# A change to a kernel

A Trainium2 kernel in Tile for eight cores. Each change is traced through the code before it is run; then its result is given, and at the end why.

## The inputs

From the reference program:

~~~python
D_MODEL = 1024
BATCH = 1
SEQ = 1024
DEPTH = 1
D_PLE = 256
RWKV_WIDTH = D_MODEL // 2
HEAD_SIZE = 64
N_HEADS = RWKV_WIDTH // HEAD_SIZE
POOL_WIDTH = D_MODEL - RWKV_WIDTH
POOL_WINDOWS = (2, 4, 8, 16)
N_POOL_GROUPS = len(POOL_WINDOWS)
POOL_GROUP = POOL_WIDTH // N_POOL_GROUPS
DECAY_LORA = 64
AAA_LORA = 64
GATE_LORA = 128
RWKV_SPLITS = (RWKV_WIDTH, 2 * RWKV_WIDTH, 3 * RWKV_WIDTH, 3 * RWKV_WIDTH + DECAY_LORA, 3 * RWKV_WIDTH + DECAY_LORA + AAA_LORA)
RWKV_IN = 3 * RWKV_WIDTH + DECAY_LORA + AAA_LORA + GATE_LORA
IN_WIDTH = RWKV_IN + POOL_WIDTH
D_FF = -(-8 * D_MODEL // (3 * 256)) * 256
ALPHA = (2.0 * DEPTH) ** 0.25
BETA = (8.0 * DEPTH) ** -0.25
LN_EPS = 1e-5
GN_EPS = 1e-5 * HEAD_SIZE
kernel_name = 'hybrid_rwkv7_pool_deepnorm'
~~~

The reference program's inputs, by name, type and shape, before any split over the cores:

~~~text
x: bfloat16 [1, 1024, 1024]
p: bfloat16 [1, 1, 1024, 256]
ln_in_g: bfloat16 [1024]
ln_in_b: bfloat16 [1024]
w_in: bfloat16 [1, 1024, 2304]
mu_shift: bfloat16 [1, 1792]
w0: bfloat16 [1, 512]
wl_up: bfloat16 [1, 64, 512]
a0: bfloat16 [1, 512]
al_up: bfloat16 [1, 64, 512]
gl_up: bfloat16 [1, 128, 512]
k_k: bfloat16 [1, 512]
k_a: bfloat16 [1, 512]
r_k: bfloat16 [1, 8, 64]
lnx_g: bfloat16 [1, 512]
lnx_b: bfloat16 [1, 512]
pool_w: bfloat16 [1, 4, 128, 128]
pool_scale: bfloat16 [1, 512]
w_out: bfloat16 [1, 1024, 1024]
ln1_g: bfloat16 [1, 1024]
ln1_b: bfloat16 [1, 1024]
ffn_gate: bfloat16 [1, 1024, 2816]
ffn_up: bfloat16 [1, 1024, 2816]
ffn_down: bfloat16 [1, 2816, 1024]
pl_proj: bfloat16 [1, 256, 1024]
pl_gate: bfloat16 [1, 1024, 1024]
ln2_g: bfloat16 [1, 1024]
ln2_b: bfloat16 [1, 1024]
~~~

## The kernel

This version passes the check below. Parts that the changes do not touch are left out, as marked.

~~~python
import ml_dtypes
import numpy as np
import concourse.bass as bass
from concourse import mybir
from concourse.kernels.custom_comms.mesh import tile_mesh_alltoall_device
from concourse.libnrt import PhysicalAddress, get_dma_mask_from_physical, logical_to_physical_core_id
from contextlib import ExitStack
AF = mybir.ActivationFunctionType
OP = mybir.AluOpType
BF = mybir.dt.bfloat16
F32 = mybir.dt.float32
ALL = ("core_a", "core_b", "hbm")
GROUPS = [list(range(8))]
CDEC = float(np.exp(-0.5))
ALPHA = float(2.0 ** 0.25)
LN_EPS = 1e-5
GN_EPS = 1e-5 * 64
NFF = 22
LEVELS = (2, 4, 8, 16, 32)
WIDE = ("ident", "rst", "up_s", "up_i", "cen", "ones")
HALF = ("id64", "us64", "u1", "l2", "l4", "l8", "l16", "l32")
KO = (0, 4, 1, 5, 2, 6, 3, 7)
# ... lines 23 to 43 left out
    def upper(b):
        return ((s // (2 * b)) == (t // (2 * b))) & ((t // b) % 2 == 1) & ((s // b) % 2 == 0)
# ... lines 46 to 71 left out
def kernel(tc, ins, outs):
    nc = tc.nc
    out = outs[0]
    V, A, G, PE, SP = nc.vector, nc.scalar, nc.gpsimd, nc.tensor, nc.sync
# ... lines 76 to 79 left out
    NT = tab.shape[1]
# ... lines 81 to 84 left out
    def cm(h, j):
        return (j // 2) * 4 + h * 2 + (j % 2)
    with ExitStack() as top:
# ... lines 88 to 92 left out
        masks = cp.tile([128, NT], BF, name="masks")
        wz = cp.tile([128, 512], BF, name="wz")
        V.memset(wz[:], 0.5)
        def warm(n, t):
            for _ in range(n):
                PE.matmul(t, lhsT=wz[:, 0:128], rhs=wz[:, 0:t.shape[-1]], start=True, stop=True)
        def mk(n):
            if n in WIDE:
                o = WIDE.index(n) * 128
                return masks[:, o:o + 128]
            o = len(WIDE) * 128 + HALF.index(n) * 64
            return masks[:, o:o + 64]
        ident = mk("ident")
        A.preload_act_table_set("natural_log_exp_and_others")
        xo = f1.tile([128, 1024], BF, name="xo")
        SP.dma_start(out=xo[:, 0:512], in_=ins["x"][0, :, 0:512])
        A.dma_start(out=xo[:, 512:1024], in_=ins["x"][0, :, 512:1024])
        vrA = f1.tile([18, 128], BF, name="vrA")
# ... lines 111 to 115 left out
        wsl = f1.tile([128, 8, 448], BF, name="wsl")
# ... lines 117 to 121 left out
        mub = f1.tile([128, 1, 64], BF, name="mub")
        for i_, o_ in ((0, 512),):
            SP.dma_start(out=mub[:, i_, :], in_=ins["mu_shift"][0:1, bass.ds(pid * 64 + o_, 64)].to_broadcast([128, 64]))
        wsh = f1.tile([128, 1, 8, 64], BF, name="wsh")
        vrB = f1.tile([10, 128], BF, name="vrB")
        vrC = fa.tile([20, 128], BF, name="vrC")
        def dup(r, n):
            return vrB[r:r + n, :].rearrange("j (h c) -> j h c", h=2)
        wal = cp.tile([128, 64], BF, name="wal")
# ... lines 131 to 142 left out
        glt = cp.tile([128, 64], BF, name="glt")
        lgx = cp.tile([128, 64], BF, name="lgx")
        lbx = cp.tile([128, 64], BF, name="lbx")
        bandt = cp.tile([128, 4, 128], BF, name="bandt")
        edget = cp.tile([128, 2, 4, 16], BF, name="edget")
        vecA = cp.tile([128, 18], F32, name="vecA")
        derl = cp.tile([128, 2], F32, name="derl")
        vec = cp.tile([128, 30], F32, name="vec")
        der = cp.tile([128, 16], F32, name="der")
        ybT = cp.tile([128, 4, 128], BF, name="ybT")
        ycat = cp.tile([128, 8, 64], BF, name="ycat")
        ysend = cp.tile([128, 8, 64], BF, name="ysend")
        pin = cp.tile([128, 256], BF, name="pin")
        plp = cp.tile([128, 2, 1024], BF, name="plp")
        hTo = cp.tile([128, 8, 130], BF, name="hTo")
        G.memset(hTo[:, :, 0:2], 0.0)
        hTa = cp.tile([128, 8, 128], BF, name="hTa")
        zs = cp.tile([128, 3, 2, 256], BF, name="zs")
        lgg = cp.tile([128, 8, 64], BF, name="lgg")
        bvg = cp.tile([128, 8, 64], BF, name="bvg")
        epsg = cp.tile([128, 1], F32, name="epsg")
        V.memset(epsg[:], GN_EPS)
        epsl = cp.tile([128, 1], F32, name="epsl")
        V.memset(epsl[:], LN_EPS)
        ln15 = cp.tile([128, 1], F32, name="ln15")
        V.memset(ln15[:], 15.0 * float(np.log(2.0)))
        rst = fa.tile([128, 4, 128], BF, name="rst")
        G.tensor_copy(out=rst[:], in_=mk("rst").unsqueeze(1).to_broadcast([128, 4, 128]))
        def ln_stats(halves, pool, tagp):
            st = pool.tile([128, 2, 6], F32, name=tagp + "st")
            mv = pool.tile([128, 2], F32, name=tagp + "mv")
            rs = pool.tile([128, 1], F32, name=tagp + "rs")
            nb = pool.tile([128, 1], F32, name=tagp + "nb")
            for q in range(2):
                V.bn_stats(out=st[:, q, :], in_=halves[q])
            V.bn_aggr(out=mv[:], in_=st[:])
            A.activation(rs[:], mv[:, 1:2], AF.Ln, bias=epsl[:])
            A.activation(rs[:], rs[:], AF.Exp, scale=-0.5)
            V.scalar_tensor_tensor(out=nb[:], in0=mv[:, 0:1], scalar=-1.0, in1=rs[:], op0=OP.mult, op1=OP.mult)
            return rs, nb
# ... lines 183 to 197 left out
        hTe = [f1.tile([128, 8, 4, 130], BF, name="hTe%d" % i) for i in range(2)]
        lsend = f1.tile([128, 2, 130], BF, name="lsend")
        lg = fa.tile([128, 8, 2, 130], BF, name="lg")
        pm = top.enter_context(tc.psum_pool(name="pm", bufs=1))
        def bank(shape, dt=F32, nm="b"):
            return pm.tile(shape, dt, name=nm, tag="ps", bufs=6)
        def bank2(shape, dt=F32, nm="c"):
            return pm.tile(shape, dt, name=nm, tag="psq", bufs=2)
        UN = {"k": (256, 8), "r": (320, 7), "v": (384, 9)}
        zp = {n: bank([128, 2, 256], F32, "z" + n) for n in UN}
        ACTE, PEE, DVEE = mybir.EngineType.Activation, mybir.EngineType.PE, mybir.EngineType.DVE
        zwarm = zp["v"][:].rearrange("p a b -> p (a b)")
        with tc.manual_schedule(engines={ACTE, PEE, DVEE}):
# ... lines 211 to 215 left out
            xh = f1.tile([128, 1024], BF, name="xh")
# ... lines 217 to 225 left out
            t1l = f1.tile([128, 2, 128], F32, name="t1l")
# ... lines 227 to 237 left out
            def vrows(r_, n_, o_):
                vps = bank2([128, 32], BF, "vps2")
                PE.transpose(vps[:, 0:n_], r_[:], ident[0:n_, 0:n_])
                V.tensor_copy(out=vec[:, o_:o_ + n_], in_=vps[:, 0:n_])
# ... lines 242 to 248 left out
        PLE = mybir.EngineType.Pool
        order = ExitStack()
        order.enter_context(tc.manual_schedule(engines={PLE}))
        wu = wp.tile([128, 8, 512], BF, name="wu", offset=16384 + 67584)
# ... lines 253 to 263 left out
        wout = wp.tile([128, 8, 1024], BF, name="wout", offset=0)
        gate = [wp.tile([128, 8, 1408], BF, name="gate%d" % i, offset=16384 + i * 22528) for i in range(2)]
        up = [wp.tile([128, 8, 1408], BF, name="up0", offset=16384 + 45056)]
        seed = hTe[1][0:1, 0, 0, 2:3]
        hTl = cp.tile([128, 8, 32], BF, name="hTl")
# ... lines 269 to 271 left out
        poolw = cp.tile([128, 4, 128], BF, name="poolw")
# ... lines 273 to 282 left out
        def halo(piece):
            V.tensor_copy(out=hTe[piece][:, 1:8, :, 1], in_=hTe[piece][:, 0:7, :, 129])
        def zmm(n, piece, which=(0, 1), ks=range(4)):
            col = UN[n][0]
            taps = 2 if n == "k" else 1
            for tap in which[:taps]:
                for k in ks:
                    kk_ = piece * 4 + k
                    lt = wsl[:, kk_, col:col + 64] if tap == 0 else wsh[:, 0, kk_, :]
                    for q in range(2):
                        for h in range(2):
                            c0 = q * 4 + h * 2
                            PE.matmul(zp[n][64 * h:64 * h + 64, q, :], lhsT=lt, rhs=hTe[piece][:, c0:c0 + 2, k, 2 - tap:130 - tap], start=(piece == 0 and tap == 0 and k == 0 and q == 0), stop=(piece == 1 and tap == taps - 1 and k == 3 and q == 1))
        E32 = ("thw", "cs", "nrm", "csm")
        def ta(shape, dt, nm):
            if nm in ("sq", "rn", "rk"):
                return fa.tile(shape, dt, name=nm, tag="e16", bufs=2)
            if nm in E32:
                return fa.tile(shape, dt, name=nm, tag="e32", bufs=4)
            return fa.tile(shape, dt, name=nm)
# ... lines 303 to 330 left out
        def c4(t):
            return t[:].rearrange("p (a b) -> p a b", a=4)
        t1s = {}
        t2s = {}
        def shift_a(n):
            vi = UN[n][1]
            ps = zp[n]
            t1s[n] = t1 = fa.tile([128, 2, 256], F32, name="t1", tag="t1", bufs=1)
            t2s[n] = t_ = fa.tile([128, 2, 256], BF, name="t2", tag="t2", bufs=1)
            G.memset(t_[0:64, 0, 0:1], 0.0)
            A.activation(t1[:], ps[:], AF.Identity, scale=der[:, vi:vi + 1])
        def shift_b(n):
            vi = UN[n][1]
            ps, t_ = zp[n], t2s[n]
            A.activation(t_[:, :, 1:256], ps[:, :, 0:255], AF.Identity, scale=vec[:, vi:vi + 1])
            A.activation(t_[64:128, :, 0], ps[0:64, :, 255], AF.Identity, scale=vec[0:64, vi:vi + 1])
            A.activation(t_[0:64, 1, 0:1], ps[64:128, 0, 255:256], AF.Identity, scale=vec[64:128, vi:vi + 1])
        def shift_g(n):
            u = list(UN).index(n)
            G.tensor_tensor(out=zs[:, u], in0=t1s[n][:], in1=t2s[n][:], op=OP.add)
        R2 = (slice(0, 64), slice(64, 128))
        def half(n, k):
            return mk(n).unsqueeze(1).to_broadcast([128, k, 64])
        LTd = ta([128, 8, 64], BF, "LTd")
        LTo = ta([64, 8, 64], BF, "LTo")
        U = fa.tile([128, 8, 64], BF, name="U", tag="U", bufs=2)
        M = fa.tile([128, 8, 64], BF, name="M", tag="M", bufs=2)
        bks = {}
        def bscores(jp):
            bks[jp] = bk = [bank([128, 2, 128]) for _ in range(2)]
            for m in range(2):
                for h in range(2):
                    j = jp * 2 + m
                    hs = R2[h]
                    PE.matmul(bk[h][0:64, m, 0:128], lhsT=bn[hs, j, 0:64], rhs=aq[hs, j, 0, :], start=True, stop=True)
                    PE.matmul(bk[h][64:128, m, 0:64], lhsT=bn[hs, j, 64:128], rhs=aq[hs, j, 0, 64:128], start=True, stop=True)
        def bevac(jp):
            gs = slice(jp * 4, jp * 4 + 4)
            for h in range(2):
                c0 = cm(h, jp * 2)
                V.tensor_tensor(out=LTd[:, c0:c0 + 2, :], in0=bks[jp][h][:, :, 0:64], in1=half("us64", 2), op=OP.mult)
            V.tensor_tensor(out=LTd[:, gs, :], in0=LTd[:, gs, :], in1=half("id64", 4), op=OP.add)
            V.tensor_tensor(out=U[:, gs, :], in0=LTd[:, gs, :], in1=half("u1", 4), op=OP.mult)
            ps = bank2([128, 4, 64])
            for i in range(4):
                for r in R2:
                    PE.matmul(ps[r, i, :], lhsT=U[r, jp * 4 + i, :], rhs=mk("id64")[r, :], start=True, stop=True)
            A.copy(M[:, gs, :], ps[:])
        uT = cp.tile([128, 2, 512], BF, name="uT")
        ups = {}
        def umm(ks):
            if 0 in ks:
                ups[0] = bank2([128, 512], F32, "ups")
            for k in ks:
                PE.matmul(ups[0][:], lhsT=hTo[:, k, 2:130], rhs=wu[:, k, :], start=(k == 0), stop=(k == 7))
        def uhalo():
            ups[1] = bank([128, 512], F32, "uph")
            for a in range(2):
                for j in range(4):
                    PE.matmul(ups[1][32 * j:32 * j + 32, :], lhsT=hTl[:, 2 * j + a, :], rhs=wu[:, 2 * j + a, :], start=(a == 0), stop=(a == 1), tile_position=(0, 32 * j))
        with tc.manual_schedule(engines={ACTE, PEE, DVEE}):
# ... lines 392 to 437 left out
            QS = (slice(0, 256), slice(256, 512))
# ... lines 439 to 469 left out
        def bc_load(nm, pool, **kw):
            t = pool.tile([128, 1024], BF, name="bc_" + nm, **kw)
            if nm.startswith("ln1"):
                G.tensor_copy(out=t[0:1, 0:1], in_=ycat[0:1, 0, 0:1])
            SP.dma_start(out=t[:], in_=ins[nm][0].unsqueeze(0).to_broadcast([128, 1024]))
            bc[nm] = t
        gv = ins["ffn_gate"][0].rearrange("(k p) c -> p k c", p=128)
        uv = ins["ffn_up"][0].rearrange("(k p) c -> p k c", p=128)
        def w_load(wt, src, q):
            SP.dma_start(out=wt[q // 2][:, :, (q % 2) * 704:(q % 2) * 704 + 704], in_=src[:, :, q * 704:q * 704 + 704])
        def w_part(wt, src, lo, hi, k0=0, k1=8):
            SP.dma_start(out=wt[1][:, k0:k1, lo:hi], in_=src[:, k0:k1, 1408 + lo:1408 + hi])
# ... lines 482 to 497 left out
        def t2(shape, dt, nm):
            return f2.tile(shape, dt, name=nm)
# ... lines 500 to 510 left out
        PT = t2([128, 8, 64], BF, "PT")
# ... lines 512 to 519 left out
        dF = fa.tile([64, 8, 64], F32, name="dF", tag="e32", bufs=4)
        G.tensor_tensor(out=dF[:], in0=ident[0:64, 0:64].unsqueeze(1).to_broadcast([64, 8, 64]), in1=f64[:].unsqueeze(2).to_broadcast([64, 8, 64]), op=OP.mult)
        def level(M, U, b, f1_, f2_, f3_, fpe):
            last = b == 32
            X = fa.tile([128, 8, 64], BF, name="X", tag="X", bufs=2)
            M2 = fa.tile([128, 8, 64], BF, name="M2", tag="M", bufs=2)
            U2 = U6 if last else fa.tile([128, 8, 64], BF, name="U2", tag="U", bufs=2)
# ... lines 527 to 559 left out
        def none():
            pass
        kb = {}
        def kscores(jp, h):
            kb[jp, h] = bk = bank2([128, 2, 256])
            for m in range(2):
                j = jp * 2 + m
                PE.matmul(bk[:, m, :], lhsT=kt[R2[h], j, :], rhs=aq[R2[h], j, :, :].rearrange("p a b -> p (a b)"), start=True, stop=True)
        def amask(jp, h):
            c0 = cm(h, jp * 2)
            V.tensor_tensor(out=AkT[:, c0:c0 + 2, :], in0=kb[jp, h][:, :, 0:128], in1=up_s.to_broadcast([128, 2, 128]), op=OP.mult)
        def qmask(jp, h):
            c0 = cm(h, jp * 2)
            A.copy(QkT[:, c0:c0 + 2, :], kb[jp, h][:, :, 128:256])
            G.tensor_tensor(out=QkT[:, c0:c0 + 2, :], in0=QkT[:, c0:c0 + 2, :], in1=up_i.to_broadcast([128, 2, 128]), op=OP.mult)
        qb = {}
        def qscores(jp, h):
            qb[jp, h] = bk = bank2([128, 2, 128])
            for m in range(2):
                j = jp * 2 + m
                PE.matmul(bk[:, m, :], lhsT=bn[R2[h], j, :], rhs=aq[R2[h], j, 1, :], start=True, stop=True)
        def bmask(jp, h):
            c0 = cm(h, jp * 2)
            V.tensor_tensor(out=QbT[:, c0:c0 + 2, :], in0=qb[jp, h][:], in1=up_i.to_broadcast([128, 2, 128]), op=OP.mult)
        def totok(src, dst, cen=False, late=False):
            ps = bank([128, 4, 128], F32 if cen else BF, "tk")
            for j in range(4):
                if cen:
                    PE.matmul(ps[:, j, :], lhsT=src[:, j, :], rhs=mk("cen"), start=True, stop=True)
                else:
                    PE.transpose(ps[:, j, :], src[:, j, :], ident)
            def evac(q, cpy=A.copy):
                cpy(dst[:, q * 4:q * 4 + 4, :].rearrange("p (h m) c -> p m h c", h=2), ps[:, 2 * q:2 * q + 2, :].rearrange("p m (h c) -> p m h c", h=2))
            if late:
                return evac
            for q in range(2):
                evac(q)
        vz4 = vz.rearrange("p (a b) -> p a b", a=4)
        def gatep():
            psg = bank([128, 8, 64])
            for c in range(8):
                PE.matmul(psg[:, c, :], lhsT=sgd[:, c, :], rhs=glt[:], start=True, stop=True)
            A.copy(gtok[:], psg[:])
        def bonus():
            for h in range(2):
                psb = bank([128, 8])
                for j in range(4):
                    c = cm(h, j)
                    PE.matmul(psb[:, c:c + 1], lhsT=rk[R2[h], j * 128:(j + 1) * 128], rhs=ones[R2[h], :], start=True, stop=True)
                A.copy(bon[:].rearrange("p (q h m) -> p q h m", q=2, h=2)[:, :, h], psb[:].rearrange("p (q h m) -> p q h m", q=2, h=2)[:, :, h])
        order.enter_context(tc.manual_schedule(engines={ACTE, PEE, DVEE}))
        yex = ExitStack()
        ycc = yex.enter_context(tc.collective(replica_groups=GROUPS, shared_outs=[ycat[:]], sems=1))
        if True:
            def vshift():
                shift_b("v")
                shift_g("v")
            M, U = level(M, U, 2, none, none, lambda: (umm(range(6, 8)), shift_a("v"), A.copy(uT[:, 0, :], ups[0][:]), V.scalar_tensor_tensor(out=rk[:], in0=rz, scalar=vec[:, 6:7], in1=k2[:], op0=OP.mult, op1=OP.mult)), lambda: (vrows(vrC, 20, 10), totok(aq[:, :, 0, :], ga[:, :, 1, :])))
            G.tensor_copy(out=bandt[:, :, 0:16], in_=edget[:, 0])
            for j in range(4):
                G.tensor_scalar(out=bh[:, j, :], in0=bn[:, j, :], scalar1=ff[:, j:j + 1], scalar2=None, op0=OP.mult)
            M, U = level(M, U, 4, lambda: V.tensor_copy(out=uT[:, 1, :], in_=ups[1][:]), lambda: amask(0, 0), lambda: (qmask(0, 0), vshift()), lambda: (uhalo(), kscores(0, 0)))
            for j in range(4):
                G.tensor_scalar(out=kh[:, j, :], in0=kt[:, j, :], scalar1=ff[:, j:j + 1], scalar2=None, op0=OP.mult)
            G.memset(PT[64:128], 0.0)
            G.memset(QhT[64:128], 0.0)
            M, U = level(M, U, 8, lambda: bmask(0, 0), lambda: amask(0, 1), lambda: (qmask(0, 1), gatep()), lambda: (kscores(0, 1), qscores(0, 0)))
            M, U = level(M, U, 16, lambda: bmask(0, 1), lambda: amask(1, 0), lambda: (qmask(1, 0), totok(vz4, vcen[:], True)), lambda: (kscores(1, 0), qscores(0, 1)))
            M, U = level(M, U, 32, lambda: bmask(1, 0), none, none, lambda: (kscores(1, 1), qscores(1, 0)))
            G.tensor_tensor(out=lgg[:], in0=gtok[:], in1=lgx[:].unsqueeze(1).to_broadcast([128, 8, 64]), op=OP.mult)
            dT = t2([128, 4, 128], BF, "dT")
            def pool_band():
                psd = bank([128, 4, 128], F32, "psd")
                for g in range(4):
                    PE.matmul(psd[:, g, :], lhsT=uT[:, 0, g * 128:g * 128 + 128], rhs=bandt[:, g, :], start=(g == 0), stop=False)
                for g in range(4):
                    PE.matmul(psd[:, g, 0:16], lhsT=uT[:, 1, g * 128:g * 128 + 128], rhs=edget[:, 1, g, :], start=False, stop=(g == 3))
                return psd
            cols = ((0, 512), (512, 768), (768, 1024))
            def hmix(n):
                lo, hi = cols[n]
                mix.append((bank if n < 2 else bank2)([128, hi - lo], F32, "mixp"))
                for k in range(lo // 128, hi // 128):
                    PE.matmul(mix[n][:, k * 128 - lo:k * 128 - lo + 128], lhsT=hTa[:, k, :], rhs=ident, start=(k * 128 == lo), stop=False)
            mix = []
            X = fa.tile([128, 8, 64], BF, name="X6", tag="X", bufs=2)
            psX = [bank([128, 4, 64]) for _ in range(2)]
            for g in range(2):
                for i in range(4):
                    PE.matmul(psX[g][64:128, i, :], lhsT=LTo[:, g * 4 + i, :], rhs=M[0:64, g * 4 + i, :], start=True, stop=True)
            V.tensor_copy(out=X[64:128, 0:4, :], in_=psX[0][64:128])
            A.copy(X[64:128, 4:8, :], psX[1][64:128])
            bonus()
            amask(1, 1)
            qmask(1, 1)
            psU = []
            for g in range(2):
                psU.append(bank([128, 4, 64]))
                for i in range(4):
                    c = g * 4 + i
                    PE.matmul(psU[g][0:64, i, :], lhsT=X[64:128, c, :], rhs=U[64:128, c, 64:128], start=True, stop=True)
                if g == 0:
                    eb = totok(bh[:], btok[:], late=True)
            psA = []
            for g in range(2):
                psA.append(bank([128, 4, 64]))
                for i in range(4):
                    c = g * 4 + i
                    PE.matmul(psA[g][:, i, :], lhsT=AkT[:, c, :], rhs=vcen[:, c, :], start=True, stop=True)
            V.tensor_copy(out=U[0:64, 0:4, 64:128], in_=psU[0][0:64])
            A.copy(U[0:64, 4:8, 64:128], psU[1][0:64])
            V.tensor_copy(out=ga[:, 0:4, 0, :], in_=psA[0][:])
            A.copy(ga[:, 4:8, 0, :], psA[1][:])
            eb(0)
            eb(1)
            ek_ = totok(kh[:], ktok[:], late=True)
            vev = totok(vz4, vtok[:], late=True)
            for q in range(2):
                vev(q, lambda o, i: V.tensor_copy(out=o, in_=i))
            ua = t2([128, 8, 2, 64], BF, "ua")
            for g in range(2):
                ps = bank([128, 4, 128])
                for i in range(4):
                    c = g * 4 + i
                    PE.matmul(ps[:, i, :], lhsT=U[:, c, :], rhs=ga[:, c].rearrange("p a b -> p (a b)"), start=True, stop=True)
                if g == 1:
                    ek_(0)
                    ek_(1)
                (V.tensor_copy if g == 0 else A.copy)(ua[:, g * 4:g * 4 + 4].rearrange("p c a b -> p c (a b)"), ps[:])
            qscores(1, 1)
            bmask(1, 1)
            psd = pool_band()
            def pmap(g):
                gs = slice(max(g * 4, 1), g * 4 + 4)
                psp = bank([64, 4, 64])
                for c in range(gs.start, gs.stop):
                    PE.matmul(psp[:, c - g * 4, :], lhsT=ua[:, c, 1, :], rhs=btok[:, c, :], start=True, stop=True)
                V.tensor_tensor(out=PT[0:64, gs], in0=psp[:, gs.start - g * 4:4], in1=dF[:, gs], op=OP.add)
            def qhat(cs_):
                ps = bank([64, 4, 128], F32, "qh")
                for i, c in enumerate(cs_):
                    h, j = (c % 4) // 2, (c // 4) * 2 + c % 2
                    PE.matmul(ps[:, i, :], lhsT=ua[:, c, 1, :], rhs=QbT[:, c, :], start=True, stop=False)
                    PE.matmul(ps[:, i, :], lhsT=ident[:, R2[h]], rhs=aq[:, j, 1, :], start=False, stop=True)
                A.copy(QhT[0:64, cs_.start:cs_.stop, :], ps[:, 0:len(cs_), :])
            ssq = t2([128, 8], F32, "ssq")
            ysq = fa.tile([128, 8, 64], F32, name="ysq", tag="e32", bufs=4)
            yc = fa.tile([128, 8, 64], BF, name="yc", tag="e16", bufs=2)
            psos = {}
            def gn_square(lo, hi):
                if hi - lo == 1:
                    A.activation(ysq[:, lo], psos[lo][:, 0], AF.Square, accum_out=ssq[:, lo:hi])
                else:
                    A.activation(ysq[:, lo:hi], psos[lo][:], AF.Square)
            def gn_sum(lo, hi):
                V.tensor_reduce(out=ssq[:, lo:hi], in_=ysq[:, lo:hi], axis=mybir.AxisListType.X, op=OP.add)
            def gn_rs(lo, hi):
                A.activation(ssq[:, lo:hi], ssq[:, lo:hi], AF.Ln, bias=epsg[:], scale=1.0 / 64)
                A.activation(ssq[:, lo:hi], ssq[:, lo:hi], AF.Exp, scale=-0.5)
            def gn_gain(lo, hi):
                V.tensor_tensor(out=yc[:, lo:hi], in0=psos[lo][:], in1=lgg[:, lo:hi], op=OP.mult)
            def gn_out(e, lo, hi, between=None):
                e.tensor_tensor(out=yc[:, lo:hi], in0=yc[:, lo:hi], in1=ssq[:, lo:hi].unsqueeze(2).to_broadcast([128, hi - lo, 64]), op=OP.mult)
                if between:
                    between()
                e.tensor_tensor(out=ysend[:, lo:hi], in0=yc[:, lo:hi], in1=bvg[:, lo:hi], op=OP.add)
            Ss = {}
            psq = {}
            def base(c):
                if c < 7:
                    psq[c] = bank2([128, 64], F32, "psq")
                    PE.matmul(psq[c][:], lhsT=ktok[:, c:c + 2, :].rearrange("p a b -> p (a b)"), rhs=vcen[:, c, :], start=True, stop=False)
                    PE.matmul(psq[c][:], lhsT=btok[:, c:c + 2, :].rearrange("p a b -> p (a b)"), rhs=ua[:, c, 0, :], start=False, stop=(c == 0))
            def state(c):
                Ss[c] = Sn = f2.tile([128, 64], BF, name="S", tag="S", bufs=7)
                if c:
                    PE.matmul(psq[c][:], lhsT=PT[:, c:c + 2, :].rearrange("p a b -> p (a b)"), rhs=Ss[c - 1][:], start=False, stop=True)
                V.tensor_copy(out=Sn[:], in_=psq[c][:])
                if c:
                    base(c + 1)
            def opart(lo, hi):
                pso = bank([128, hi - lo, 64], F32, "pso")
                psos[lo] = pso
                for c in range(lo, hi):
                    PE.matmul(pso[:, c - lo, :], lhsT=QkT[:, c, :], rhs=vcen[:, c, :], start=(c == lo), stop=False)
                    PE.matmul(pso[:, c - lo, :], lhsT=QbT[:, c, :], rhs=ua[:, c, 0, :], start=False, stop=False)
            def spart(c, lo, hi):
                PE.matmul(psos[lo][:, c - lo, :], lhsT=QhT[:, c, :], rhs=Ss[c - 1][:], start=False, stop=(c == hi - 1))
            def ymix(k):
                for n, (lo, hi) in enumerate(cols):
                    PE.matmul(mix[n][:], lhsT=ybT[:, k, :], rhs=wout[:, 4 + k, lo:hi], start=False, stop=False)
            G.tensor_tensor(out=bvg[:], in0=vtok[:], in1=bon[:].unsqueeze(2).to_broadcast([128, 8, 64]), op=OP.mult)
            G.tensor_tensor(out=bvg[:], in0=bvg[:], in1=lbx[:].unsqueeze(1).to_broadcast([128, 8, 64]), op=OP.add)
            G.tensor_tensor(out=bvg[:], in0=bvg[:], in1=gtok[:], op=OP.mult)
            base(0)
            state(0)
            pmap(0)
            base(1)
            hmix(0)
            A.copy(dT[:], psd[:])
            state(1)
            pmap(1)
            state(2)
            qhat(range(1, 4))
            hmix(1)
            state(3)
            psy = bank([128, 4, 128], F32, "psy")
            for g in range(4):
                PE.matmul(psy[:, g, :], lhsT=poolw[:, g, :], rhs=dT[:, g, :], start=True, stop=True)
            def yb(gs):
                for g in gs:
                    A.activation(ybT[:, g, :], psy[:, g, :], AF.Identity, scale=vec[:, 10 + g:11 + g])
            opart(0, 4)
            for c in range(1, 4):
                spart(c, 0, 4)
            yb(range(2))
            gn_square(0, 4)
            state(4)
            qhat(range(4, 6))
            state(5)
            gn_sum(0, 4)
            yb(range(2, 4))
            qhat(range(6, 8))
            gn_rs(0, 4)
            state(6)
            gn_gain(0, 4)
            opart(4, 6)
            spart(4, 4, 6)
            spart(5, 4, 6)
            opart(6, 7)
            spart(6, 6, 7)
            gn_square(4, 6)
            gn_sum(4, 6)
            gn_square(6, 7)
            gn_out(G, 0, 4)
            opart(7, 8)
            spart(7, 7, 8)
            hmix(2)
            ymix(0)
            ymix(1)
            pps = bank2([128, 2, 128], BF, "ppT")
            for k in range(2):
                PE.transpose(pps[:, k, :], pin[:, k * 128:(k + 1) * 128], ident)
            pT = cp.tile([128, 2, 128], BF, name="pT")
            ymix(2)
            ymix(3)
            gn_gain(4, 6)
            gn_gain(6, 7)
            gn_square(7, 8)
            gn_gain(7, 8)
            gn_rs(4, 8)
            up.append(wp.tile([128, 8, 1408], BF, name="up1", offset=16384 + 67584))
            gn_out(V, 4, 8, lambda: G.tensor_copy(out=up[1][0:1, 0, 0:1], in_=yc[0:1, 4, 0:1]))
            A.copy(pT[:], pps[:])
            pqs = []
            def pproj(n):
                pqs.append(bank2([128, 512], F32, "ppp"))
                warm(2 * n, pqs[n][:])
                for k in range(2):
                    PE.matmul(pqs[n][:], lhsT=pT[:, k, :], rhs=plp[:, k, n * 512:n * 512 + 512], start=(k == 0), stop=(k == 1))
            pp = cp.tile([128, 1024], BF, name="pp")
            pproj(0)
            A.copy(pp[:, 0:512], pqs[0][:])
            yinc = ycc.remote_dma_broadcast_einops(ycat[:], ysend[:], remote_sem=ycc.sems[0], rearrange="R P S F -> S P R F")
            fbs.close()
            fas.close()
            for o_ in (512, 960):
                G.tensor_copy(out=up[1][0:1, 0, o_:o_ + 1], in_=ysend[0:1, 0, 0:1])
            G.tensor_copy(out=gate[1][0:1, 2, 0:1], in_=ysend[0:1, 0, 0:1])
            for o_ in (256, 1024):
                G.tensor_copy(out=gate[1][0:1, 0, o_:o_ + 1], in_=ysend[0:1, 0, 0:1])
            ycc.wait_inc(ycc.sems[0], yinc, acquire=[ycat[:]])
            yex.close()
        with tc.sbuf_pool(name="back", bufs=1, reuse_waits="tile") as bp:
            w_part(up, uv, 0, 512)
            w_part(gate, gv, 0, 256, 2, 8)
            for glo, ghi, lo, hi in ((256, 1024, 512, 960), (1024, 1408, 960, 1408)):
                w_part(gate, gv, glo, ghi)
                w_part(up, uv, lo, hi)
            down = bp.tile([128, NFF, 1024], BF, name="down")
            if True:
                yps = [bank([128, 2, 128], BF, "yps") for _ in range(2)]
                yaT = bp.tile([128, 4, 128], BF, name="yaT")
                for k in range(4):
                    PE.transpose(yps[k // 2][:, k % 2, :], ycat[:, 2 * k:2 * k + 2, :].rearrange("p a b -> p (a b)"), ident)
                V.tensor_copy(out=yaT[:, 0:2], in_=yps[0][:])
                A.copy(yaT[:, 2:4], yps[1][:])
                for n, (lo, hi) in enumerate(cols):
                    for k in range(4):
                        PE.matmul(mix[n][:], lhsT=yaT[:, k, :], rhs=wout[:, k, lo:hi], start=False, stop=(k == 3))
                bc_load("ln1_g", bp)
                bc_load("ln1_b", bp)
                plg = wp.tile([128, 8, 1024], BF, name="plg", offset=0)
                SP.dma_start(out=plg[:], in_=ins["pl_gate"][0].rearrange("(k p) c -> p k c", p=128))
                x1 = bp.tile([128, 1024], BF, name="x1", tag="x1", bufs=1)
                st1 = bp.tile([128, 3, 6], F32, name="st1")
                mv1 = bp.tile([128, 2], F32, name="mv1")
                rs1 = bp.tile([128, 1], F32, name="rs1")
                nb1 = bp.tile([128, 1], F32, name="nb1")
                for n in range(3):
                    V.bn_stats(out=st1[:, n, :], in_=mix[n][:])
                V.bn_aggr(out=mv1[:], in_=st1[:])
                A.activation(rs1[:], mv1[:, 1:2], AF.Ln, bias=epsl[:])
                A.activation(rs1[:], rs1[:], AF.Exp, scale=-0.5)
                V.scalar_tensor_tensor(out=nb1[:], in0=mv1[:, 0:1], scalar=-1.0, in1=rs1[:], op0=OP.mult, op1=OP.mult)
                for lo, hi in ((0, 256), (256, 512)):
                    V.tensor_scalar(out=x1[:, lo:hi], in0=mix[0][:, lo:hi], scalar1=mv1[:, 0:1], scalar2=rs1[:], op0=OP.subtract, op1=OP.mult)
                    A.activation(x1[:, 512 + lo:512 + hi], mix[1][:, lo:hi] if lo < 256 else mix[2][:], AF.Identity, bias=nb1[:], scale=rs1[:])
                G.tensor_copy(out=down[0:1, 0, :].rearrange("p (q c) -> p q c", q=2)[:, :, 0], in_=x1[0:1, 0:2])
                for f, c in ((11, 0), (11, 512), (17, 512), (20, 512)):
                    G.tensor_copy(out=down[0:1, f, c:c + 1], in_=x1[0:1, 0:1])
                dv = ins["ffn_down"][0].rearrange("(k p) c -> p k c", p=128)
                cuts = ((0, 512), (512, 896), (896, 1024))
                for f0, f1_ in ((0, 11), (11, 22)):
                    SP.dma_start(out=down[:, f0:f1_, 0:512], in_=dv[:, f0:f1_, 0:512])
                for f0, f1_ in ((0, 11), (11, 17), (17, 20), (20, 22)):
                    SP.dma_start(out=down[:, f0:f1_, 512:1024], in_=dv[:, f0:f1_, 512:1024])
                h1T = bp.tile([128, 8, 128], BF, name="h1T")
                pproj(1)
                transpose_affine(x1, h1T, vec, 14, 22, KO, (0, 1, 2, 3))
                A.copy(pp[:, 512:1024], pqs[1][:])
                hb = bp.tile([128, 1024], BF, name="hb")
                G.tensor_tensor(out=hb[:], in0=x1[:], in1=bc["ln1_g"][:], op=OP.mult)
                G.tensor_tensor(out=hb[:], in0=hb[:], in1=bc["ln1_b"][:], op=OP.add)
                fT = bp.tile([128, NFF, 128], BF, name="fT")
                for b in range(6):
                    nb_ = min(4, NFF - 4 * b)
                    pg = bank([128, nb_, 128], F32, "pg")
                    pu = bank([128, nb_, 128], F32, "pu")
                    for wt, ps in ((gate, pg), (up, pu)):
                        first = b == 0 and wt is gate
                        for i, k in [(i, k) for k in KO for i in range(nb_)] if first else [(i, k) for i in range(nb_) for k in range(8)]:
                            f = 4 * b + i
                            PE.matmul(ps[:, i, :], lhsT=wt[f // 11][:, k, (f % 11) * 128:(f % 11) * 128 + 128], rhs=h1T[:, k, :], start=(i == 0 and k == 0) if first else (k == 0), stop=(i == nb_ - 1 and k == KO[-1]) if first else (k == 7))
                    sl = bp.tile([128, 4, 128], BF, name="sl", tag="sl", bufs=2)
                    A.activation(sl[:, 0:nb_, :], pg[:], AF.Silu)
                    V.tensor_tensor(out=fT[:, 4 * b:4 * b + nb_, :], in0=sl[:, 0:nb_, :], in1=pu[:], op=OP.mult)
                ee = bp.tile([128, 1024], F32, name="ee", tag="ee", bufs=1)
                for n in range(2):
                    ns = slice(n * 512, n * 512 + 512)
                    ps = bank([128, 512], F32, "plps")
                    for k in range(8):
                        PE.matmul(ps[:], lhsT=h1T[:, k, :], rhs=plg[:, k, ns], start=(k == 0), stop=(k == 7))
                    A.activation(ee[:, ns], ps[:], AF.Tanh, scale=0.5)
                    V.tensor_scalar(out=ee[:, ns], in0=ee[:, ns], scalar1=0.5, scalar2=0.5, op0=OP.mult, op1=OP.add)
                    V.tensor_tensor(out=ee[:, ns], in0=ee[:, ns], in1=pp[:, ns], op=OP.mult)
                    V.scalar_tensor_tensor(out=ee[:, ns], in0=hb[:, ns], scalar=ALPHA, in1=ee[:, ns], op0=OP.mult, op1=OP.add)
                clo = cuts[2][0]
                eeb = bp.tile([128, 1024 - clo], BF, name="eeb")
                V.tensor_copy(out=eeb[:], in_=ee[:, clo:1024])
                bc_load("ln2_g", wp, offset=16384 + 16384)
                bc_load("ln2_b", wp, offset=16384 + 16384 + 2048)
                A.preload_act_table_set("natural_log_exp_and_others")
                outs_ = ((0, 256), (256, 512), (512, 768), (768, 1024))
                h2 = bp.tile([128, 1024], F32, name="h2")
                st = bp.tile([128, 3, 6], F32, name="l2st")
                mv = bp.tile([128, 2], F32, name="l2mv")
                rs = bp.tile([128, 1], F32, name="l2rs")
                nb = bp.tile([128, 1], F32, name="l2nb")
                for n, (lo, hi) in enumerate(cuts):
                    ps = bank2([128, hi - lo], F32, "dps")
                    if n == 2:
                        PE.matmul(ps[:], lhsT=ident, rhs=eeb[:], start=True, stop=False)
                    for f in range(NFF):
                        PE.matmul(ps[:], lhsT=fT[:, f, :], rhs=down[:, f, lo:hi], start=(f == 0 and n < 2), stop=(f == NFF - 1))
                    if n < 2:
                        V.tensor_tensor(out=h2[:, lo:hi], in0=ps[:], in1=ee[:, lo:hi], op=OP.add)
                    V.bn_stats(out=st[:, n, :], in_=h2[:, lo:hi] if n < 2 else ps[:])
                V.bn_aggr(out=mv[:], in_=st[:])
                A.activation(rs[:], mv[:, 1:2], AF.Ln, bias=epsl[:])
                A.activation(rs[:], rs[:], AF.Exp, scale=-0.5)
                ob = [wp.tile([128, hi - lo], BF, name="ob%d" % lo, offset=16384 + 16384 + 4096 + 2 * lo) for lo, hi in outs_]
                every = [wp.tile([128, 8, hi - lo], BF, name="every%d" % lo, offset=16384 + 16 * lo) for lo, hi in outs_]
                xh2 = bp.tile([128, 1024], BF, name="xh2", tag="x1", bufs=1)
                V.scalar_tensor_tensor(out=h2[:, 0:256], in0=h2[:, 0:256], scalar=mv[:, 0:1], in1=bc["ln2_g"][:, 0:256], op0=OP.subtract, op1=OP.mult)
                V.scalar_tensor_tensor(out=nb[:], in0=mv[:, 0:1], scalar=-1.0, in1=rs[:], op0=OP.mult, op1=OP.mult)
                V.scalar_tensor_tensor(out=ob[0][:], in0=h2[:, 0:256], scalar=rs[:], in1=bc["ln2_b"][:, 0:256], op0=OP.mult, op1=OP.add)
                for lo, hi in ((256, 512), (512, 768), (768, clo), (clo, 1024)):
                    A.activation(xh2[:, lo:hi], ps[:] if lo == clo else h2[:, lo:hi], AF.Identity, bias=nb[:], scale=rs[:])
                for n in range(1, 4):
                    lo, hi = outs_[n]
                    V.tensor_tensor(out=xh2[:, lo:hi], in0=xh2[:, lo:hi], in1=bc["ln2_g"][:, lo:hi], op=OP.mult)
                    V.tensor_tensor(out=ob[n][:], in0=xh2[:, lo:hi], in1=bc["ln2_b"][:, lo:hi], op=OP.add)
            order.close()
            with tc.collective(replica_groups=GROUPS, shared_outs=[e[:] for e in every], sems=2 * len(outs_)) as cc:
                for arm in tc.SwitchCoreId([PLE, mybir.EngineType.SP, ACTE], n=128):
                    rank = arm.logical % 8
                    phys = [logical_to_physical_core_id(arm.logical - rank + r, arm.node_id_4) for r in range(8)]
                    masks = [get_dma_mask_from_physical(phys[r], phys[0]) for r in range(8)]
                    if rank:
                        pa = PhysicalAddress.from_phys(phys[0], node_id=arm.node_id_4)
                        for n in range(len(outs_)):
                            cc.remote_dma(every[n][:, rank, :], ob[n][:], remote_sem=cc.sems[2 * n + rank // 4], pid=pa.pnc, routing_id=pa.rid, dma_engine_mask=masks[rank])
                    else:
                        cc.wait_entry_barrier(synchronizes=[e[:] for e in every])
                        sides = (range(1, 4), range(4, 8))
                        incs = [sum(masks[r].bit_count() for r in side) for side in sides]
                        def put(n, side):
                            lo, hi = outs_[n]
                            if side < 0:
                                A.dma_start(out=out[0, 0:128, lo:hi], in_=ob[n][:])
                                return
                            rs_ = sides[side]
                            here = every[n][:, rs_.start:rs_.stop, :]
                            cc.wait_inc(cc.sems[2 * n + side], incs[side], acquire=[here])
                            SP.dma_start(out=out[0, rs_.start * 128:rs_.stop * 128, lo:hi].rearrange("(r p) f -> p r f", p=128), in_=here)
                        for n, side in ((0, -1), (1, -1), (2, -1), (3, -1), (0, 0), (0, 1), (1, 0), (1, 1), (2, 0), (2, 1), (3, 0), (3, 1)):
                            put(n, side)
~~~

## The check

Each version is built for the chip and then run in the instruction-level simulator with its race detector on. The run must end, and the outputs must be finite and agree with the reference within bounds. A version can fail by a data race, a semaphore race, a deadlock, NaN or inf, wrong values, a read of memory that it has not written, or a refusal by the build. The simulator fills memory that was never written with NaN and refuses most reads of bytes that still belong to an earlier tile. Tile gives a tile its slot at its first write; tiles of one tag take their slots in the order in which the code first writes them, while other ready work may be reordered; a deadlock over slots is found when the kernel is built.

## Change 1, to the kernel above

~~~diff
--- before.py
+++ after.py
@@ -778,7 +778,7 @@
             qhat(range(4, 6))
             state(5)
             gn_sum(0, 4)
-            yb(range(2, 4))
+            yb(range(2, 3))
             qhat(range(6, 8))
             gn_rs(0, 4)
             state(6)
@@ -802,12 +802,13 @@
                 PE.transpose(pps[:, k, :], pin[:, k * 128:(k + 1) * 128], ident)
             pT = cp.tile([128, 2, 128], BF, name="pT")
             ymix(2)
-            ymix(3)
             gn_gain(4, 6)
             gn_gain(6, 7)
             gn_square(7, 8)
             gn_gain(7, 8)
             gn_rs(4, 8)
+            yb(range(3, 4))
+            ymix(3)
             up.append(wp.tile([128, 8, 1408], BF, name="up1", offset=16384 + 67584))
             gn_out(V, 4, 8, lambda: G.tensor_copy(out=up[1][0:1, 0, 0:1], in_=yc[0:1, 4, 0:1]))
             A.copy(pT[:], pps[:])
~~~

### Trace

1. Hunk 1 shortens `yb(range(2, 4))` to `yb(range(2, 3))`, so ACT writes `ybT[:, 2]` there and leaves `ybT[:, 3]` for later. Hunk 2 moves `ymix(3)` from directly after `ymix(2)` to after `gn_rs(4, 8)`, and puts `yb(range(3, 4))` just before it. Touched: `psy` (tag `ps`, 6 slots), `ybT`, `vec[:, 13:14]`, `wout[:, 7]` and `mix[0..2]`. No shape or semaphore is named.

2. Is every slice of `ybT` still written once and before its read? `yb(range(2))` writes 0 and 1, `yb(range(2, 3))` writes 2, and `yb(range(3, 4))` writes 3. The readers are `lhsT=ybT[:, k, :]` in `ymix(0)`, `ymix(1)`, `ymix(2)`, and now `ymix(3)` after the write of slice 3. The ACT-to-PE dependency is a tile dependency tracked by Tile. All four slices are covered.

3. Operands of the moved activation: `psy[:, 3, :]` was filled by the loop `for g in range(4)` before `opart(0, 4)`. The scale `vec[:, 13:14]` comes from `vrows(vrC, 20, 10)`, which fills columns 10 to 29 during the first `level` call. ACT reads PSUM and writes SBUF bf16, which is legal. `psy` has 128*4 fp32, one whole bank.

4. Does the longer life of `psy` exhaust tag `ps`? From `psy` on, the writes of that tag are psy, pso0, qh(4-6), qh(6-8), pso4, pso6, pso7. `mix[0]` and `mix[1]` also sit in this tag until `back`; `mix[2]` is `bank2`. When qh(6-8) is first written the live set can be mix0, mix1, psy, pso0, qh46, qh68: six, exactly full. Earlier tiles (psd, both psp, qh(1-3)) have readers written before this point: `A.copy(dT[:], psd[:])`, the `PT` additions and the `QhT` copy.

5. pso4 then needs one return. `A.copy(QhT...)` of qh46 stands before `yb(range(2, 3))` on ACT and waits only for its own matmuls, so a slot returns. pso6 takes the slot of qh68, whose copy stands before `gn_rs(0, 4)`. pso7 is the tight one: live are mix0, mix1, psy, pso4, pso6, so the sixth must come from pso0.

6. Can pso0 be freed without pso7? Its readers are `gn_square(0, 4)` on ACT and `gn_gain(0, 4)` on DVE. On DVE, `gn_gain(0, 4)` follows the copy of `state(6)`, whose PE matmul stands before `opart(4, 6)`. Neither waits for `opart(7, 8)`. The sum is 6 of 6, with the release upstream of the demand, and slots come from a free pool, so the long-held mix banks do not block a rotation. The deadlock suspicion fails at `gn_gain(0, 4)`.

7. Is there a cycle among the ordered engines at the new place? ACT runs `gn_square(7, 8)`, `gn_rs(4, 8)`, `yb(3)`, `A.copy(pT[:], pps[:])`. `gn_rs` waits for DVE `gn_sum(4, 6)` and ACT's own squares, all from earlier PE work. PE runs `opart(7, 8)`, `spart(7, 7, 8)`, `hmix(2)`, `ymix(0)`, `ymix(1)`, the `pps` transposes, `ymix(2)`, `ymix(3)`, then `pproj(0)`. `ymix(3)` waits for ACT `yb(3)`, and nothing ACT does up to there needs `ymix(3)`. `pT`'s copy needs only the transposes. No edge returns.

8. Tag `psq`, two slots: `mix[2]` and `pps` are live; `pqs[0]` waits for the `pT` copy, which follows `yb(3)` on ACT. `ymix(3)` allocates nothing. The chain stays forward.

9. Accumulation in `mix`: `ymix(3)` uses `start=False, stop=False` and comes before the `yaT` matmuls that carry `stop=(k == 3)`. The Trainium skill says a matmul without the first flag adds where the written bit is set; each mix has its own bank, so the `start` of `pproj` clears bits elsewhere. Every term is still added once, with its order unchanged in each bank.

10. PSUM collisions: the late ACT read of `psy` shares its bank with no one, since two live tiles never share a bank. `yps` in `back` comes after the last read of `psy`. `wout`'s bytes are reused by `plg` at offset 0 only after the `yaT` matmuls, later than `ymix(3)`. `up1` covers `wu`, which `ymix(3)` does not read.

11. The riskiest effect is psy's extra life making pso7 the sixth live bank; `gn_gain(0, 4)`, upstream of `opart(7, 8)`, closes it. The remaining work is the same arithmetic issued later, so the forecast is that the version passes, with a slightly later `pT` copy as the only cost.

Verdict before the run: it passes the check (chance of passing: 95 in 100).

### Result

The version passed the check.

## Why change 1 passed

A near version read memory that it had not written, or went out of bounds:

~~~text
concourse.bass_interp.WorkerFailure: Worker process crashed during simulation: 1 (exit code 1), 2 (exit code 1), 3 (exit code 1), 4 (exit code 1), 5 (exit code 1), 6 (exit code 1), 7 (exit code 1), 8 (exit code 1)
Worker 1 raised RuntimeError: Attempt to read data for sbuf tensor ybT_156 (id: 25) accessed memory that's uninitialized
(The other workers' errors are in this exception's `raised`, and on stderr.)
~~~

From that version to this one:

~~~diff
--- before.py
+++ after.py
@@ -803,5 +803,4 @@
             pT = cp.tile([128, 2, 128], BF, name="pT")
             ymix(2)
-            ymix(3)
             gn_gain(4, 6)
             gn_gain(6, 7)
@@ -810,4 +809,5 @@
             gn_rs(4, 8)
             yb(range(3, 4))
+            ymix(3)
             up.append(wp.tile([128, 8, 1408], BF, name="up1", offset=16384 + 67584))
             gn_out(V, 4, 8, lambda: G.tensor_copy(out=up[1][0:1, 0, 0:1], in_=yc[0:1, 4, 0:1]))
~~~

The easiest place to break is the last quarter of `ybT`. Change 1 leaves `ybT[:, 3]` unwritten at the middle call, `yb(range(2, 3))`; its only writer is now `yb(range(3, 4))`, after `gn_rs(4, 8)`. Its one reader is `ymix(3)`, through `lhsT=ybT[:, k, :]`. Because `ymix(3)` moved to the line after that write, Tile sees the read follow the write and makes PE wait for ACT.

The near version had `ymix(3)` still directly after `ymix(2)`, ahead of `yb(range(3, 4))`. There was then no earlier write to wait for, and all eight workers crashed. Worker 1 reports that `ybT_156` "accessed memory that's uninitialized". The message does not name the instruction; it is one of the three matmuls of `ymix(3)`, since moving that line is the whole difference.

The later `yb(range(3, 4))`, which reads `psy`, also keeps `psy` alive past `opart(7, 8)`. With `mix[0]`, `mix[1]`, `psy` and the output tiles starting at 4 and 6, the tile starting at 7 is the sixth of `bufs=6`. It fits because `gn_gain(0, 4)`, the last reader of the first output tile, needs nothing after it.

The rule comes from the code and the message: dependencies follow the order in which the code writes the accesses, so a write must stand before its read.

On a chip. No chip run of this version is shown, and a pass in the simulator leaves that open.

The trace in hindsight. The forecast was right. Step 2 decided it: all four slices are written, and slice 3 just before its reader; the near run confirms that this order matters. Steps 4 to 6 count the six slots correctly, and the pass settles the deadlock doubt there and in step 7.

Step 11 is false in "a slightly later `pT` copy as the only cost": the three matmuls of `ymix(3)` also wait for ACT to pass `gn_rs(4, 8)`, as step 7 itself says, and the bank of `psy` is held longer.

Step 3's claim that `vrows(vrC, 20, 10)` runs in the first `level` call rests on the left-out body of `level`. That "pso6 takes the slot of qh68" in step 5 is a guess about slot choice, on which nothing depends.

To carry over. When part of a tile's fill is moved later, list every reader of that slice and check that each stands after the moved write in the code. Then recount the slots of the PSUM tag whose source tile now lives longer.
